# Modulated trunk: latent attention, gated delta-rule mixer and convolutional feed-forward sublayers

A Trainium2 kernel in Tile, and a series of changes to it. Each change is traced through the code, then its result is given.

The kernel runs four sublayers in turn over 512 tokens of width 1024, keeping the residual stream in the four `xs` tiles and forming most large products from high and low F32R parts accumulated in PSUM. In `odd`, `projs` yields a 16-column block and then one projected 128-column block at a time in the order of `ORDER`; each block is convolved or gated on the scalar and vector engines, and generators such as `k_chain`, `q_chain`, `invert` and `y_chain` are advanced by `pump` after each block. A side generator applies the previous layer-norm affine and accumulates the modulation sums meanwhile, and `drain` finishes all generators before the four blocks of the recurrence. Large SBUF tiles and PSUM tiles come from tagged pools with the slot counts in `BUFS` and `ps`, and DRAM scratch carries per-head results between layouts. Waits are derived from tile accesses; `after` and `behind` add edges, and `manual_schedule` keeps the tensor engine in code order during the projections of `odd`.

## The inputs

The reference program's inputs, by name, type and shape:

~~~text
x: float32 [1, 512, 1024]
c: float32 [1, 1024]
e_mod_w: float32 [1, 1024, 3072]
e_mod_b: float32 [1, 3072]
e_w_in: float32 [1, 1024, 1476]
e_pool_w: float32 [1, 4, 128, 128]
e_pool_scale: float32 [1, 512]
e_kv_norm: float32 [1, 128]
e_w_uk: float32 [1, 8, 128, 64]
e_w_uv: float32 [1, 8, 128, 64]
e_w_out: float32 [1, 1024, 1024]
e_ln_g: float32 [1, 1024]
e_ln_b: float32 [1, 1024]
o_mod_w: float32 [1, 1024, 3072]
o_mod_b: float32 [1, 3072]
o_w_in: float32 [1, 1024, 4112]
o_conv_w: float32 [1, 4, 3072]
o_a_log: float32 [1, 8]
o_dt_bias: float32 [1, 8]
o_out_norm: float32 [1, 128]
o_w_out: float32 [1, 1024, 1024]
o_ln_g: float32 [1, 1024]
o_ln_b: float32 [1, 1024]
f_mod_w: float32 [2, 1024, 3072]
f_mod_b: float32 [2, 3072]
f_w_up: float32 [2, 1024, 5376]
f_conv_w: float32 [2, 3, 5376]
f_conv_b: float32 [2, 5376]
f_w_down: float32 [2, 2688, 1024]
f_ln_g: float32 [2, 1024]
f_ln_b: float32 [2, 1024]
~~~

## The kernel

This version passes the check below. Parts that the changes do not touch are left out, as marked.

~~~python
import math
from contextlib import ExitStack
import concourse.bass as bass
import concourse.tile as tile
from concourse import bass_utils, mybir
from concourse.masks import make_identity, make_lower_triangular, make_upper_triangular
from concourse._compat import with_exitstack
F32 = mybir.dt.float32
F32R = mybir.dt.float32r
AF = mybir.ActivationFunctionType
ALU = mybir.AluOpType
P = 128
S = 512
D = 1024
NB = S // P
KC = D // P
DFF = 2688
NF = DFF // P
ALPHA = 4.0 ** 0.25
LN_EPS = 1e-5
RMS_EPS = 1e-6
class Trunk:
    def __init__(self, ctx, tc, a, out, subs):
        self.tc, self.nc, self.a, self.out, self.subs = tc, tc.nc, a, out, subs
        pool = lambda name, **k: ctx.enter_context(tc.tile_pool(name=name, **k))
        self.const = pool("const", bufs=1)
        self.sm = pool("small", bufs=2)
        self.big = pool("big", bufs=1)
        self.psum = pool("psum", bufs=5, space=bass.MemoryType.PSUM)
        self.dram = pool("scratch", bufs=1, space=bass.MemoryType.DRAM)
        self.uid = 0
        self.started = None
        self.hold = None
        self.gens = []
        self.parts = {}
        self.turns = {}
        self.made = None
    def nm(self, s):
        self.uid += 1
        return f"{s}_{self.uid}"
    def after(self, inst, prev):
        self.tc.add_manual_dep(inst.ins, prev.ins.name, mybir.DependencyInfo(mybir.DependencyClass.NoSync, mybir.DependencyReason.DATA), reason="order")
    def behind(self, inst, prev):
        self.tc.add_manual_dep(inst.ins, prev.ins.name, mybir.DependencyInfo(mybir.DependencyClass.Sync, mybir.DependencyReason.DATA), reason="order")
    def go(self, gen, rate=1):
        item = [gen, rate]
        self.gens.append(item)
        return item
    def pump(self, n=1):
        for _ in range(n):
            for item in list(self.gens):
                for _ in range(item[1]):
                    if next(item[0], self) is self:
                        self.gens.remove(item)
                        break
    def drain(self):
        while self.gens:
            self.pump()
    BUFS = {"wr": 3, "wh": 5, "wl": 5, "h4": 8, "g4": 14, "t": 5, "c": 5, "x": 4, "xn": 2, "gate": 1, "mr": 2, "acc": 1}
    def b(self, tag, shape, dt=F32):
        return self.big.tile(shape, dt, tag=tag, name=self.nm(tag), bufs=self.BUFS[tag])
    def s(self, shape, tag, dt=F32, bufs=2):
        return self.sm.tile(shape, dt, tag=tag, name=self.nm(tag), bufs=bufs)
    def ps(self, tag="chain"):
        return self.psum.tile([P, 512], F32, tag=tag, name=self.nm(tag), bufs={"main": 4, "chain": 3, "side": 1}[tag])
    def split(self, src, shape, htag, ltag, lo_eng=None):
        nc = self.nc
        hi, lo = self.b(htag, shape, F32R), self.b(ltag, shape, F32R)
        nc.scalar.activation(hi, src, AF.Copy)
        (lo_eng or nc.vector).tensor_tensor(lo, src, hi.bitcast(F32), op=ALU.subtract)
        return hi, lo
    def mm3(self, ps, l, r, start, stop):
        mm = self.nc.tensor.matmul
        inst = mm(ps, l[0], r[0], start=start, stop=False)
        mm(ps, l[0], r[1], start=False, stop=False)
        mm(ps, l[1], r[0], start=False, stop=stop)
        return inst
    def load_w(self, src, c0, n=P, lo_eng=None, tags=("wh", "wl")):
        raw = self.b("wr", [P, KC, n])
        self.nc.sync.dma_start(raw, src[:, c0:c0 + n].rearrange("(k p) n -> p k n", p=P))
        return self.split(raw, [P, KC, n], *tags, lo_eng)
    def load_rows(self, src, r0, tags=("wh", "wl"), lo_eng=None):
        raw = self.b("wr", [P, D])
        self.nc.sync.dma_start(raw, src[r0:r0 + P, :])
        return self.split(raw, [P, D], *tags, lo_eng)
    FIRST = 5
    ORDER = [(t[0], int(t[1])) for t in ("g0 g1 g2 g3 g4 k0 k1 k2 k3 k4 k5 k6 k7 q0 q1 q2 q3 g5 "
                                         "q4 q5 q6 q7 v0 v1 v2 v3 v4 v5 v6 v7 g6 g7").split()]
    QUIET = [("q", 5), ("q", 6), ("q", 7), ("v", 0)]
    YS = [("v", 1), ("v", 3), ("v", 5), ("v", 7)]
    def tiles(self, kind):
        if kind == "f":
            return [(n * P, P) for f in range(NF) for n in (f, NF + f)]
        if kind == "o":
            col = {"g": 3 * D, "k": D, "q": 0, "v": 2 * D}
            return [(4 * D, 16)] + [(col[k] + n * P, P) for k, n in self.ORDER]
        return [(1152, P), (1280, P), (1408, 68), (1024, P)] + [(512 + j * P, P) for j in range(4)] + [(j * P, P) for j in (3, 2, 1, 0)]
    def prefetch(self, i, lo_eng=None):
        self.pre = []
        if i < len(self.subs):
            kind, l = self.subs[i]
            src = self.a[{"e": "e_w_in", "o": "o_w_in", "f": "f_w_up"}[kind]][l]
            self.pre = [self.load_w(src, *t, lo_eng) for t in self.tiles(kind)[:self.FIRST]]
    TURN = {0: 2, 2: 3}
    def proj(self, ps, w, h, cols=slice(0, S), ks=range(KC)):
        for k in ks:
            inst = self.mm3(ps[:, cols], [t[:, k, :] for t in w], [t[k // 2][:, k % 2, cols] for t in h], k == 0, k == KC - 1)
        return inst
    def projs(self, src, tiles, h, start=None, lo_eng=None):
        nc = self.nc
        first = self.FIRST if start is None else 4
        ws, pss = [], []
        if start is None:
            ws = self.pre
            pss = [self.ps("main" if n < 4 else "side") for n in range(first)]
            for n, (t, w, p) in enumerate(zip(tiles, ws, pss)):
                inst = self.proj(p[:t[1]], w, h, slice(0, S // 2))
                if n in self.TURN:
                    self.after(self.turns[self.TURN[n]], inst)
            self.turns = {}
        else:
            done = [0] * first
            made = 0
            next(start)
            for b, nk in enumerate(self.BLOCKS):
                made += nk
                for t in tiles[len(ws):min(first, len(ws) + 2)]:
                    ws.append(self.load_w(src, *t, nc.gpsimd))
                    pss.append(self.ps("main" if len(pss) < 4 else "side"))
                todo = list(enumerate(zip(tiles, ws, pss)))
                late = b == len(self.BLOCKS) - 2
                if late:
                    next(start)
                for n, (t, w, p) in todo:
                    self.proj(p[:t[1]], w, h, ks=range(done[n], made))
                    done[n] = made
                if not late and b + 1 < len(self.BLOCKS):
                    next(start)
        AHEAD = 3 if self.kind == "o" else 2
        eng = lambda n: lo_eng[n] if isinstance(lo_eng, list) else lo_eng
        ahead = [self.load_w(src, *t, eng(first + n)) for n, t in enumerate(tiles[first:first + AHEAD])]
        for t, w, p in zip(tiles, ws, pss):
            if start is None:
                self.proj(p[:t[1]], w, h, slice(S // 2, S))
            yield p[:t[1]]
        for n in range(first, len(tiles)):
            m = tiles[n][1]
            p = self.ps("main")
            self.proj(p[:m], ahead.pop(0), h)
            if n + AHEAD < len(tiles):
                ahead.append(self.load_w(src, *tiles[n + AHEAD], eng(n + AHEAD)))
            yield p[:m]
    def load_x(self, tb, t, c):
        self.nc.sync.dma_start(t, self.a["x"][0, tb * P:(tb + 1) * P, c])
        return t
    def columns(self, parts, name):
        nc = self.nc
        st = self.s([P, P], "stage")
        inst = nc.gpsimd.memset(st, 0.0)
        if self.started is not None:
            self.after(inst, self.started)
        r = 0
        for ap, n in parts:
            nc.sync.dma_start(st[r:r + n, :], ap)
            r += n
        p = self.ps()
        nc.tensor.transpose(p[:, :P], st, self.ident)
        o = self.const.tile([P, r], F32, name=name)
        nc.vector.tensor_copy(o[:, :r], p[:, :r])
        return o
    def setup(self):
        nc, a, c = self.nc, self.a, self.const
        self.xs = [self.b("x", [P, D]) for _ in range(NB)]
        self.ident = c.tile([P, P], F32, name="ident")
        make_identity(nc, self.ident)
        self.junk = c.tile([P, P], F32, name="junk")
        nc.vector.memset(self.junk, 1.0)
        self.ones = c.tile([P, P], F32R, name="ones")
        nc.vector.tensor_copy(self.ones, self.junk)
        self.mhalf = c.tile([P, 32], F32, name="mhalf")
        nc.vector.memset(self.mhalf, -0.5)
        self.cs = self.columns([(a["c"][0].rearrange("(k p) -> k p", p=P), KC)], "cs")
        nc.scalar.activation(self.cs[:, :KC], self.cs[:, :KC], AF.Silu)
        kind, l = self.subs[0]
        self.pc0 = self.columns([(a[kind + "_mod_b"][l, 0:2 * D].rearrange("(r p) -> r p", p=P), 16)], "pc0")
        nc.vector.tensor_scalar(self.pc0[:, KC:], self.pc0[:, KC:], 1.0, None, op0=ALU.add)
    def params(self):
        a = self.a
        parts = []
        for i, (kind, l) in enumerate(self.subs):
            parts.append((a[kind + "_mod_b"][l, 0:2 * D].rearrange("(r p) -> r p", p=P), 16))
            parts.append((a[kind + "_ln_g"][l].rearrange("(r p) -> r p", p=P), 8))
            parts.append((a[kind + "_ln_b"][l].rearrange("(r p) -> r p", p=P), 8))
        self.pc = self.columns(parts, "pc")
    def mod_acc(self, i, j):
        nc = self.nc
        kind, l = self.subs[i]
        w = self.a[kind + "_mod_w"][l]
        kind = self.kind
        acc = self.b("acc", [P, D])
        for k in range(KC):
            c = self.cs[:, k:k + 1]
            n = D if kind == "f" else 512
            for q in range(D // n):
                part = acc[:, q * n:(q + 1) * n]
                raw = self.b("g4" if kind == "f" else "mr", [P, n])
                nc.sync.dma_start(raw, w[k * P:(k + 1) * P, j * D + q * n:j * D + (q + 1) * n])
                if self.mod_off_dve:
                    r = part if k == 0 else raw
                    inst = nc.scalar.activation(r, raw, AF.Copy, scale=c)
                    if k:
                        nc.gpsimd.tensor_tensor(part, part, r, op=ALU.add)
                    elif self.hold is not None:
                        self.after(inst, self.hold)
                elif k == 0:
                    nc.vector.tensor_scalar(part, raw, c, None, op0=ALU.mult)
                else:
                    nc.vector.scalar_tensor_tensor(part, raw, c, part, op0=ALU.mult, op1=ALU.add)
            yield
        return acc
    def mod_cols(self, i, j):
        nc = self.nc
        acc = yield from self.mod_acc(i, j)
        yield
        o = self.s([P, KC], f"modc{j}")
        for q in range(2):
            self.sum_rows(acc[:, q * 512:(q + 1) * 512], o[:, 4 * q:4 * q + 4])
            yield
        nc.vector.tensor_tensor(o, o, self.pc[:, 32 * i + 8 * j:32 * i + 8 * j + 8], op=ALU.add)
        return o
    def sum_rows(self, acc, out, tag="side"):
        n = out.shape[1]
        p = self.ps(tag)
        for k in range(n):
            self.nc.tensor.transpose(p[:, k * P:(k + 1) * P], acc[:, k * P:(k + 1) * P], self.ident)
        self.nc.vector.tensor_reduce(out, p[:, :n * P].rearrange("p (k n) -> p k n", n=P), op=ALU.add, axis=mybir.AxisListType.X)
    def mod_gb(self, i):
        nc = self.nc
        sc = yield from self.mod_cols(i, 1)
        sh = yield from self.mod_cols(i, 0)
        G = self.s([P, KC], "G")
        nc.vector.tensor_scalar(G, sc, 1.0, None, op0=ALU.add)
        B = sh
        if i > 0:
            c0 = 32 * (i - 1) + 16
            B = self.s([P, KC], "B")
            nc.vector.tensor_tensor(B, self.pc[:, c0 + 8:c0 + 16], G, op=ALU.mult)
            nc.vector.tensor_tensor(B, B, sh, op=ALU.add)
            nc.vector.tensor_tensor(G, G, self.pc[:, c0:c0 + 8], op=ALU.mult)
        self.GB = (G, B)
    def mod_gate(self, i):
        nc = self.nc
        kind, l = self.subs[i]
        acc = yield from self.mod_acc(i, 2)
        for q in range(2):
            row, part = self.b("mr", [1, 512]), acc[0:1, q * 512:(q + 1) * 512]
            nc.sync.dma_start(row, self.a[kind + "_mod_b"][l:l + 1, 2 * D + q * 512:2 * D + (q + 1) * 512])
            nc.gpsimd.tensor_tensor(part, part, row, op=ALU.add)
        g = self.b("gate", [P, D])
        for h in range(2):
            part = acc[:, h * 512:(h + 1) * 512]
            hi, lo = self.b("mr", [P, 512], F32R), self.b("mr", [P, 512], F32R)
            nc.scalar.activation(hi, part, AF.Copy)
            nc.gpsimd.tensor_tensor(lo, part, hi.bitcast(F32), op=ALU.subtract)
            yield
            p = self.ps("side")
            nc.tensor.matmul(p, self.ones, hi, start=True, stop=False)
            nc.tensor.matmul(p, self.ones, lo, start=False, stop=True)
            nc.scalar.activation(g[:, h * 512:(h + 1) * 512], p, AF.Copy)
        self.gate = g
    def side(self, i):
        yield from self.affine(i)
        yield from self.mod_gate(i)
        if i == 0:
            self.params()
        if i + 1 < len(self.subs):
            yield from self.mod_gb(i + 1)
    def new_h(self):
        return ([self.b("h4", [P, 2, S], F32R) for _ in range(4)], [self.b("h4", [P, 2, S], F32R) for _ in range(4)])
    def make_h(self, tb, xn, h):
        nc = self.nc
        G, B = self.GB
        cols = slice(tb * P, (tb + 1) * P)
        for q in range(2):
            p = self.ps()
            for c in range(4):
                k = 4 * q + c
                self.turned = nc.tensor.transpose(p[:, c * P:(c + 1) * P], xn[:, k * P:(k + 1) * P], self.ident)
                self.turns.setdefault(tb, self.turned)
            t = p.rearrange("p (c n) -> p c n", n=P)
# ... lines 291 to 300 left out
    BLOCKS = (2, 2, 1, 1, 1, 1)
# ... lines 302 to 352 left out
    def residual(self, tb, q, ps, x=None):
        nc = self.nc
        c = slice(q * 512, (q + 1) * 512)
        if tb not in self.parts:
            self.parts[tb] = (self.s([P, 2, 6], "st", bufs=5), [])
        st, xs = self.parts[tb]
        if x is None:
            x = self.xs[tb][:, c]
        nc.vector.tensor_tensor(ps, ps, self.gate[:, c], op=ALU.mult)
        nc.vector.scalar_tensor_tensor(x, x, ALPHA, ps, op0=ALU.mult, op1=ALU.add)
        nc.vector.bn_stats(st[:, q, :], x)
        xs.append(x)
# ... lines 365 to 392 left out
    def load_ln(self, i, *tags):
        kind, l = self.subs[i]
        self.lng, self.lnb = (self.b(t, [P, D]) for t in tags)
        for t, n in ((self.lng, "_ln_g"), (self.lnb, "_ln_b")):
            self.nc.sync.dma_start(t, self.a[kind + n][l:l + 1, :].partition_broadcast(P))
    def affine(self, i):
        if i > 0:
            self.load_ln(i - 1, "gate", "acc")
            for n, x in enumerate(self.xs):
                inst = self.nc.gpsimd.tensor_tensor(x, x, self.lng, op=ALU.mult)
                if n == 0:
                    self.behind(inst, self.hold or self.made)
                yield
                self.nc.gpsimd.tensor_tensor(x, x, self.lnb, op=ALU.add)
                yield
    def ffn(self, i, l, h):
# ... lines 409 to 415 left out
        for (c0, _), p in zip(tiles, self.projs(a["f_w_up"][l], tiles, h, self.begin)):
# ... lines 417 to 419 left out
            for k in (1, 2):
                nc.vector.scalar_tensor_tensor(t[:, k:], p[:, :S - k], cw[:, 2 * NF * (2 - k) + n:2 * NF * (2 - k) + n + 1],
                                               t[:, k:], op0=ALU.mult, op1=ALU.add)
            av.append(t)
            if len(av) == 2:
                f = n - NF
                nc.scalar.activation(av[0], av[0], AF.Silu)
                nc.vector.tensor_tensor(gs[f // 2][:, f % 2, :], av[0], av[1], op=ALU.mult)
                av = []
                self.pump()
        self.drain()
        hn = self.new_h() if i + 1 < len(self.subs) else None
        pss = [[self.ps(("chain", "side", "main")[max(0, 2 * tb + q - 2) if 2 * tb + q < 4 else 2]) for q in range(2)] for tb in range(NB)]
        LAST = 5
        def mms(tb, q, f, w, g):
            return self.mm3(pss[tb][q], [t[:, f % 2, tb * P:(tb + 1) * P] for t in g],
                            [t[:, q * 512:(q + 1) * 512] for t in w], f == 0, f == NF - 1)
        late = []
        for j in range(len(gs)):
            n = min(2, NF - 2 * j)
            tag = ("wh", "wl") if j == 0 else ("h4", "h4") if j < len(gs) - 3 else ("g4", "g4")
            g = self.split(gs[j][:, :n, :], [P, n, S], *tag)
            for f in range(2 * j, 2 * j + n):
                w = self.load_rows(a["f_w_down"][l], f * P, ("wh", "wl") if f <= NF - LAST else ("g4", "g4"))
                if f < NF - LAST:
                    for tb in range(NB):
                        for q in range(2):
                            mms(tb, q, f, w, g)
                else:
                    late.append((f, w, g))
        self.prefetch(i + 1)
        turned = []
        for tb in range(NB):
            for q in range(2):
                for f, w, g in late:
                    inst = mms(tb, q, f, w, g)
                    if tb > 1 and hn is not None and (q, f) == (0, late[2][0]):
                        self.after(inst, turned[tb - 2])
            self.epilogue(i, tb, pss[tb], hn)
            turned.append(self.turned)
        return hn
    def run(self):
        self.setup()
        h = self.new_h()
        for i, (kind, l) in enumerate(self.subs):
            self.begin = self.start(h) if i == 0 else None
            self.kind = kind
            self.mod_off_dve = kind != "f"
            self.hold = None
            h = {"e": self.even, "o": self.odd, "f": self.ffn}[kind](i, l, h)
    def out_proj(self, i, wsrc, lhs):
        kept = self.BUFS["wh"]
        pss = {}
        def mms(tb, q, f, start, stop):
            return self.mm3(pss[tb][q], lhs(tb, f), [t[:, q * 512:(q + 1) * 512] for t in w[f]], start, stop)
# ... lines 475 to 506 left out
        def load(q, g, *tags):
            raw = self.b("wr", [P, 2, 512])
            self.nc.sync.dma_start(raw, wsrc[2 * g * P:(2 * g + 2) * P, q * 512:(q + 1) * 512].rearrange("(k p) n -> p k n", p=P))
            return self.split(raw, [P, 2, 512], *tags)
        def mms(tb, q, f, w):
            return self.mm3(pss[tb][q], lhs(tb, f), [t[:, f % 2, :] for t in w[f // 2]], f == 0, f == KC - 1)
# ... lines 513 to 535 left out
    def even(self, i, l, h):
        nc, a = self.nc, self.a
        mm, tr = nc.tensor.matmul, nc.tensor.transpose
        NEG = -1e30
        PAD = 16
# ... lines 541 to 562 left out
        def topk():
            for tb in range(1, NB):
                acc = mb[tb]
                for r in range(16):
                    m8 = self.s([P, 8], "m8")
                    nc.vector.max(m8, acc)
                    nc.vector.match_replace(acc, m8, acc, -3e38)
                    if r % 8 == 7:
                        yield
                nc.vector.tensor_scalar(acc, acc, -2e38, NEG, op0=ALU.is_gt, op1=ALU.mult)
# ... lines 573 to 624 left out
        def keys():
            for j in range(4):
                p = self.ps()
                mm(p, wk[:, 2 * j:2 * j + 2, :], cknT, start=True, stop=True)
                nc.scalar.activation(kT[j // 2][:, j % 2, :], p, AF.Copy)
                yield
            for tb in range(NB):
                p = self.ps()
                mm(p, cknT[:, tb * P:(tb + 1) * P], wv, start=True, stop=True)
                nc.scalar.activation(vs[tb // 2][:, tb % 2, :], p, AF.Copy)
                yield
# ... lines 636 to 646 left out
        TT = ("main", "chain", "chain", "chain")
        LT = ("main", "main", "chain", "chain")
# ... lines 649 to 737 left out
    def odd(self, i, l, h):
        nc, a = self.nc, self.a
        win = a["o_w_in"][l]
        H = 8
        mm, tr = nc.tensor.matmul, nc.tensor.transpose
        def k1(name, n=P):
            return self.s([P, n], name, bufs=1)
        def bc(ap, n):
            return ap.unsqueeze(2).to_broadcast([P, ap.shape[1], n])
        def over(ap, m):
            return ap.unsqueeze(1).to_broadcast([P, m, ap.shape[1]])
# ... lines 749 to 755 left out
        NH = NB * H
# ... lines 757 to 766 left out
        dram = lambda name, shape: self.dram.tile(shape, F32, name=name)
# ... lines 768 to 770 left out
        put = lambda d, hd, t: nc.sync.dma_start(d[:, :, hd * P:(hd + 1) * P].rearrange("t p d -> p t d"), t)
        def gate(hd, p):
            gt = self.b("t", [P, S])
            inst = nc.scalar.activation(gt, p, AF.Silu)
            if self.exp is not None:
                self.after(inst, self.exp)
            nc.sync.dma_start(og_d[hd], gt)
            return inst
        def scalars(ba, silu):
            p = self.ps()
            for tb in range(NB):
# ... lines 782 to 809 left out
            rh, rl = (t[0] for t in self.rows)
            nc.scalar.activation(rh, p[:H], AF.Copy)
            nc.vector.tensor_tensor(rl, p[:H], rh.bitcast(F32), op=ALU.subtract)
            p = self.ps()
            for n, m in enumerate((up, low, self.ones.bitcast(F32))):
                mm(p[:, NH * n:NH * n + NH], m, g, start=True, stop=True)
            nc.vector.tensor_copy(gc, p[:, :NH])
            inst = nc.scalar.activation(ex, p[:, :3 * NH], AF.Exp)
            self.after(inst, silus[-1])
            self.exp = inst
            nc.vector.tensor_scalar(t1, bz, 0.0, None, op0=ALU.is_ge)
            nc.vector.tensor_tensor(beta, t1, be, op=ALU.max)
            nc.vector.tensor_scalar(t1, be, 1.0, None, op0=ALU.add)
            nc.vector.reciprocal(t1, t1)
            nc.vector.tensor_tensor(beta, beta, t1, op=ALU.mult)
        def decays(heads):
            for hd in heads:
                p = self.ps()
                for n, r in enumerate(self.rows):
                    mm(p, sel[:, hd, :], r[0], start=n == 0, stop=n == 1)
                nc.vector.tensor_tensor(v4(p), v4(p), bc(hcol(gc, hd), P), op=ALU.subtract)
                nc.scalar.activation(p, p, AF.Abs)
                inst = nc.scalar.activation(dec(hd), v4(p), AF.Exp, scale=-1.0)
                self.after(inst, self.exp)
                self.exp = inst
        def conv(c0, p, out=None):
            n = c0 // P
            t = self.b("t", [P, S])
            nc.scalar.activation(t, p, AF.Identity, scale=cw[:, 72 + n:73 + n])
            for k in (1, 2, 3):
                nc.vector.scalar_tensor_tensor(t[:, k:], p[:, :S - k], cw[:, 24 * (3 - k) + n:24 * (3 - k) + n + 1], t[:, k:], op0=ALU.mult, op1=ALU.add)
            late.append(lambda: nc.scalar.activation(t if out is None else out, t, AF.Silu))
            return t
        def silu():
            for fn in late:
                inst = fn()
                self.after(inst, self.exp)
                if self.hold is None:
                    self.hold = inst
            late.clear()
        def tok_major(src):
            p = self.ps()
            for tb in range(NB):
                tr(pc(p, tb), pc(src, tb), self.ident)
            return p
        def sumsq(p, ss, hd):
            for tb in range(NB):
                nc.scalar.activation(self.junk, pc(p, tb), AF.Square, accum_out=ss[:, tb * H + hd:tb * H + hd + 1])
        pairs = lambda n: [self.b("g4", [P, 2, NB, P]) for _ in range(n)]
        one = lambda t, hd: t[hd // 2][:, hd % 2, :, :]
        row = lambda t: t.rearrange("p t s -> p (t s)")
        kT, dect, At, qT, Yt = pairs(4), pairs(4), pairs(4), [], []
        kh, qh = lambda hd: row(one(kT, hd)), lambda hd: row(one(qT, hd))
        dec, A, Y = lambda hd: one(dect, hd), lambda hd: one(At, hd), lambda hd: one(Yt, hd)
        def k_chain(hd):
            for _ in range(3 if hd < 2 else 2):
                yield
            p = tok_major(kh(hd))
            sumsq(p, ssk, hd)
            rsqrt(rk, ssk, hd)
            kd = self.b("c", [P, NB, P])
            nc.vector.tensor_tensor(kd, v4(p), bc(hcol(er, hd), P), op=ALU.mult)
            put(kd_d, hd, kd)
            nc.gpsimd.tensor_tensor(hcol(rb, hd), hcol(rk, hd), hcol(beta, hd), op=ALU.mult)
            nc.gpsimd.tensor_tensor(hcol(br2, hd), hcol(rb, hd), hcol(rk, hd), op=ALU.mult)
            yield
            p = self.ps()
            for tb in range(NB):
                mm(pc(p, tb), pc(kh(hd), tb), pc(kh(hd), tb), start=True, stop=True)
            for tb in range(NB):
                nc.vector.scalar_tensor_tensor(A(hd)[:, tb, :], pc(p, tb), br2[:, tb * H + hd:tb * H + hd + 1], dec(hd)[:, tb, :], op0=ALU.mult, op1=ALU.mult)
            nc.sync.dma_start(a_d[hd].rearrange("t c s -> c t s"), A(hd))
        def rsqrt(out, ss, hd):
            nc.vector.tensor_scalar(hcol(out, hd), hcol(ss, hd), RMS_EPS, None, op0=ALU.add)
            nc.gpsimd.tensor_tensor(hcol(out, hd), hcol(out, hd), self.mhalf[:, :NB], op=ALU.pow)
        def v_chain(hd, v):
            yield
            yield
            p = tok_major(v)
            vb = self.b("c", [P, NB, P])
            nc.vector.tensor_tensor(vb, v4(p), bc(hcol(rb, hd), P), op=ALU.mult)
            put(vb_d, hd, vb)
        def q_chain(hd):
            yield
            yield
            sumsq(tok_major(qh(hd)), ssq, hd)
            rsqrt(fq, ssq, hd)
            yield
            p = self.ps()
            for tb in range(NB):
                mm(pc(p, tb), pc(kh(hd), tb), pc(qh(hd), tb), start=True, stop=True)
            at = self.b("c", [P, NB, P])
            nc.vector.tensor_tensor(at, v4(p), dec(hd), op=ALU.mult)
            nc.gpsimd.tensor_tensor(at, at, over(up, NB), op=ALU.mult)
            put(at_d, hd, at)
        def invert():
            ad = a_d.rearrange("h t c s -> (h t) c s")
            As = self.b("xn", [P, 32, 32])
            Xs = self.b("xn", [P, 32, 32])
            for q in range(NB):
                r = slice(32 * q, 32 * q + 32)
                nc.sync.dma_start(As[r], ad[:, r, r])
            nc.vector.memset(Xs, 0.0)
            nc.vector.memset(Xs.rearrange("p i j -> p (i j)")[:, ::33], 1.0)
            for j in range(31):
                n, m = 31 - j, j + 1
                t = self.b("c", [P, 256])
                tv = t[:, :n * m].rearrange("p (i k) -> p i k", k=m)
                nc.vector.tensor_tensor(tv, As[:, j + 1:, j:j + 1].to_broadcast([P, n, m]), Xs[:, j:j + 1, :m].to_broadcast([P, n, m]), op=ALU.mult)
                nc.vector.tensor_tensor(Xs[:, j + 1:, :m], Xs[:, j + 1:, :m], tv, op=ALU.subtract)
                if j % 10 == 9:
                    yield
            nc.vector.tensor_copy(As, Xs.rearrange("p i j -> p j i"))
            nc.sync.dma_start(x_d.rearrange("q b i j -> (q b) i j"), Xs)
            nc.sync.dma_start(xt_d.rearrange("q b i j -> (q b) i j"), As)
        Xc = []
        def y_chain(pr):
            if pr == 0:
                Xc.append(self.b("xn", [P, NH, 32]))
                for q in range(NB):
                    nc.sync.dma_start(Xc[0][32 * q:32 * q + 32], x_d[q].rearrange("b i j -> i b j"))
            Yt.extend(pairs(1))
            nc.gpsimd.memset(Yt[pr], 0.0)
            A, y = (t[pr].rearrange("p e t s -> p (e t) s") for t in (At, Yt))
            blocks = range(2 * NB)
            for q in range(NB):
                r = slice(32 * q, 32 * q + 32)
                nc.sync.dma_start(y[r, :, r], xt_d[q, 2 * NB * pr:2 * NB * (pr + 1)].rearrange("b i j -> i b j"))
            yield
            p = self.ps()
            for n in blocks:
                c = y[:, n, :].rearrange("p (a b c) -> p a b c", b=2, c=32)[:, :, 1, :]
                mm(p[:, 64 * n:64 * n + 64], A[:, n, :], c, start=True, stop=True)
            s1 = self.b("c", [P, 2 * NB, 2, 32])
            nc.scalar.activation(s1, p.rearrange("p (n a c) -> p n a c", a=2, c=32), AF.Copy)
            yield
            p = self.ps()
            for a, r in ((0, slice(0, 32)), (1, slice(64, 96))):
                for n in blocks:
                    mm(p[r, 32 * n:32 * n + 32], Xc[0][r, 2 * NB * pr + n, :], s1[r, n, a, :], start=True, stop=True)
            for a, r in ((0, slice(0, 32)), (1, slice(64, 96))):
                nc.vector.tensor_scalar(y[r, :, 64 * a + 32:64 * a + 64], p[r, :2 * P].rearrange("p (n c) -> p n c", c=32), -1.0, None, op0=ALU.mult)
            yield
            p, q = self.ps(), self.ps()
            c64 = lambda p, n: p[:64, n * 64:(n + 1) * 64]
            w64 = lambda p: p[:64, :].rearrange("p (n s) -> p n s", s=64)
            for n in blocks:
                tr(c64(p, n), y[:64, n, :64], self.ident[:64, :64])
            for n in blocks:
                mm(c64(q, n), A[64:, n, :64], y[64:, n, 64:], start=True, stop=True)
            x64, z64 = (self.b("c", [64, 2 * NB, 64]) for _ in range(2))
            nc.scalar.activation(x64, w64(p), AF.Copy)
            nc.scalar.activation(z64, w64(q), AF.Copy, scale=-1.0)
            yield
            p = self.ps()
            for n in blocks:
                mm(c64(p, n), x64[:, n, :], z64[:, n, :], start=True, stop=True)
            nc.scalar.activation(y[:64, :, 64:], w64(p), AF.Copy)
        silus, late, self.exp, self.rows = [], [], None, ([], [])
        sel = self.b("xn", [H, H, P], F32R)
        nc.vector.tensor_copy(sel, self.ident[:H, :H].unsqueeze(2).to_broadcast([H, H, P]))
        lo = [nc.gpsimd] * (len(self.ORDER) + 1)
        for kind, n in self.QUIET:
            lo[1 + self.ORDER.index((kind, n))] = nc.vector
        side, todo = None, []
        with self.tc.manual_schedule(engines={mybir.EngineType.PE}):
            out = self.projs(win, self.tiles("o"), h, self.begin, lo)
            ba = self.b("c", [16, S])
            nc.scalar.activation(ba, next(out), AF.Copy)
            for kind, hd in self.ORDER:
                p = next(out)
                if kind == "g":
                    silus.append(gate(hd, p))
                    if hd == 0:
                        todo = scalars(ba, silus[0])
                        next(todo)
                    elif hd == 4:
                        for _ in todo:
                            pass
                elif kind == "k":
                    conv(D + hd * P, p, kh(hd))
                    if hd < 3:
                        decays(range(3 * hd, min(H, 3 * hd + 3)))
                    if hd > 1:
                        silu()
                    if hd == 2:
                        side = self.go(self.side(i))
                    self.go(k_chain(hd))
                elif kind == "q":
                    if hd % 2 == 0:
                        qT += pairs(1)
                    conv(hd * P, p, qh(hd))
                    silu()
                    self.go(q_chain(hd))
                    if hd in (0, 6):
                        side[1] = hd // 6
                    if hd == 2:
                        self.go(invert())
                    if hd == 7:
                        nc.vector.scalar_tensor_tensor(c2, br2, -1.0, eg, op0=ALU.mult, op1=ALU.mult)
                else:
                    v = conv(2 * D + hd * P, p)
                    silu()
                    self.go(v_chain(hd, v))
                    if hd == 3:
                        nc.vector.tensor_scalar(fq, fq, P ** -0.5, None, op0=ALU.mult)
                if (kind, hd) in self.YS:
                    self.go(y_chain(self.YS.index((kind, hd))))
                self.pump()
        self.drain()
        state = self.b("acc", [P, H, P])
        ys = {}
        def load(d, tag, tb):
            t = self.b(tag, [P, H, P])
            src = d[:, :, tb * P:(tb + 1) * P].rearrange("h p s -> p h s") if d is og_d else d[tb].rearrange("p (h d) -> p h d", d=P)
            nc.sync.dma_start(t, src)
            return t
        def step(tb, grp, vb, kd, at):
            late = tb >= 2
            ps = lambda: self.ps("chain" if late else "main")
            hs = range(4 * grp, 4 * grp + 4)
            gs = slice(4 * grp, 4 * grp + 4)
            cs = slice(tb * P, (tb + 1) * P)
            col = lambda t, hd: t[:, tb * H + hd:tb * H + hd + 1]
            st, R = state[:, gs, :], vb[:, gs, :]
            if tb > 0:
                p = ps()
                for n, hd in enumerate(hs):
                    mm(pc(p, n), kh(hd)[:, cs], st[:, n, :], start=True, stop=True)
                for n, hd in enumerate(hs):
                    nc.vector.scalar_tensor_tensor(R[:, n, :], pc(p, n), col(c2, hd), R[:, n, :], op0=ALU.mult, op1=ALU.add)
                p = ps()
                o = self.b("c", [P, 4, P])
                for n, hd in enumerate(hs):
                    mm(pc(p, n), qh(hd)[:, cs], st[:, n, :], start=True, stop=True)
                for n, hd in enumerate(hs):
                    nc.scalar.activation(o[:, n, :], pc(p, n), AF.Copy, scale=col(eg, hd))
                yield
            p = ps()
            for n, hd in enumerate(hs):
                mm(pc(p, n), Y(hd)[:, tb, :], R[:, n, :], start=True, stop=True)
            vp = self.b("c", [P, 4, P])
            nc.scalar.activation(vp, v4(p), AF.Copy)
            yield
            if tb < NB - 1:
                p = ps()
                for n, hd in enumerate(hs):
                    mm(pc(p, n), kd[:, hd, :], vp[:, n, :], start=True, stop=True)
                for n, hd in enumerate(hs):
                    if tb > 0:
                        nc.vector.scalar_tensor_tensor(st[:, n, :], st[:, n, :], col(el, hd), pc(p, n), op0=ALU.mult, op1=ALU.add)
                if tb == 0:
                    nc.vector.tensor_copy(st, v4(p))
            p = ps()
            for n, hd in enumerate(hs):
                mm(pc(p, n), at[:, hd, :], vp[:, n, :], start=True, stop=True)
            if tb > 0:
                nc.vector.tensor_tensor(R, o, v4(p), op=ALU.add)
            else:
                nc.vector.tensor_copy(R, v4(p))
            yield
        def out_norm(tb, o, og):
            ss = self.s([P, H], "oss")
            for hd in range(H):
                nc.scalar.activation(self.junk, o[:, hd, :], AF.Square, accum_out=ss[:, hd:hd + 1])
            f = fq[:, tb * H:(tb + 1) * H]
            nc.vector.tensor_tensor(ss, ss, f, op=ALU.mult)
            nc.vector.tensor_tensor(ss, ss, f, op=ALU.mult)
            nc.vector.tensor_scalar(ss, ss, 1.0 / P, RMS_EPS, op0=ALU.mult, op1=ALU.add)
            nc.gpsimd.tensor_tensor(ss, ss, self.mhalf[:, :H], op=ALU.pow)
            nc.vector.tensor_tensor(ss, ss, f, op=ALU.mult)
            yield
            nc.vector.tensor_tensor(o, o, bc(ss, P), op=ALU.mult)
            yield
            tag = "h4" if tb == 1 else "g4"
            yh, yl = self.b(tag, [P, KC, P], F32R), self.b(tag, [P, KC, P], F32R)
            for q in range(2):
                p = self.ps()
                for n in range(4):
                    tr(pc(p, n), o[:, 4 * q + n, :], self.ident)
                t, hi, lo = (u[:, 4 * q:4 * q + 4, :] for u in (og, yh, yl))
                nc.vector.scalar_tensor_tensor(t, v4(p), cw[:, 96:97], t, op0=ALU.mult, op1=ALU.mult)
                nc.scalar.activation(hi, t, AF.Copy)
                nc.vector.tensor_tensor(lo, t, hi.bitcast(F32), op=ALU.subtract)
            ys[tb] = (yh, yl)
        first = self.out_proj(i, a["o_w_out"][l], lambda tb, f: [t[:, f, :] for t in ys[tb]])
        ld = lambda tb: [load(d, tag, tb) for d, tag in ((vb_d, "h4"), (kd_d, "h4"), (at_d, "h4"), (og_d, "xn"))]
        nxt = ld(0)
        steps = KC
        for tb in range(NB):
            vb, kd, at, og = nxt
            gens = [step(tb, grp, vb, kd, at) for grp in range(2)]
            if tb < NB - 1:
                nxt = ld(tb + 1)
            for _ in range(3 if tb else 2):
                for gen in gens:
                    next(gen)
                    self.pump()
                    if 1 in ys and steps:
                        steps -= 1
                        next(first)
            self.go(out_norm(tb, vb, og))
        self.drain()
        for _ in first:
            pass
        return self.hn
_INS = ["x", "c", "e_mod_w", "e_mod_b", "e_w_in", "e_pool_w", "e_pool_scale", "e_kv_norm", "e_w_uk", "e_w_uv", "e_w_out",
        "e_ln_g", "e_ln_b", "o_mod_w", "o_mod_b", "o_w_in", "o_conv_w", "o_a_log", "o_dt_bias", "o_out_norm", "o_w_out",
        "o_ln_g", "o_ln_b", "f_mod_w", "f_mod_b", "f_w_up", "f_conv_w", "f_conv_b", "f_w_down", "f_ln_g", "f_ln_b"]
@with_exitstack
def trunk_kernel(ctx: ExitStack, tc: tile.TileContext, a, out, subs=(("e", 0), ("f", 0), ("o", 0), ("f", 1))):
    Trunk(ctx, tc, a, out, subs).run()
def kernel(**inputs):
    import numpy as _np
    import concourse.bacc as _bacc
    from concourse.bass_utils import run_bass_kernel_spmd as _run
    nc = _bacc.Bacc("TRN2", target_bir_lowering=False, num_devices=1)
    arrays, aps = {}, {}
    for name in _INS:
        arr = _np.ascontiguousarray(inputs[name])
        arrays[f"in_{name}_dram"] = arr
        aps[name] = nc.dram_tensor(f"in_{name}_dram", arr.shape, mybir.dt.from_np(arr.dtype), kind="ExternalInput").ap()
    out = nc.dram_tensor("out_0_dram", (1, S, D), F32, kind="ExternalOutput").ap()
# ... lines 1133 to 1137 left out
~~~

## The check

Each version is built for the chip and then run in the instruction-level simulator with its race detector on. The run must end, and the outputs must be finite and agree with the reference within bounds. A version can fail by a data race (a PSUM bank conflict among them), a semaphore race, a deadlock, NaN or inf, wrong values, a read of memory that it has not written, or a refusal by the build. The simulator fills memory that was never written with NaN and refuses most reads of bytes that still belong to an earlier tile. Tile gives a tile its slot at its first write; tiles of one tag take their slots in the order in which the code first writes them, while other ready work may be reordered; a deadlock over slots is found when the kernel is built.

## Change 1, to the kernel above

~~~diff
--- before.py
+++ after.py
@@ -84,10 +84,10 @@
         self.nc.sync.dma_start(raw, src[r0:r0 + P, :])
         return self.split(raw, [P, D], *tags, lo_eng)
     FIRST = 5
-    ORDER = [(t[0], int(t[1])) for t in ("g0 g1 g2 g3 g4 k0 k1 k2 k3 k4 k5 k6 k7 q0 q1 q2 q3 g5 "
-                                         "q4 q5 q6 q7 v0 v1 v2 v3 v4 v5 v6 v7 g6 g7").split()]
-    QUIET = [("q", 5), ("q", 6), ("q", 7), ("v", 0)]
-    YS = [("v", 1), ("v", 3), ("v", 5), ("v", 7)]
+    ORDER = [(t[0], int(t[1])) for t in ("g0 g1 g2 g3 g4 k0 k1 k2 k3 k4 k5 k6 k7 q0 q1 q2 q3 g5 g6 "
+                                         "q4 q5 q6 q7 v0 v1 v2 v3 v4 v5 v6 v7 g7").split()]
+    QUIET = [("q", 4), ("q", 5), ("q", 6)]
+    YS = [("q", 6), ("q", 7), ("v", 1), ("v", 2)]
     def tiles(self, kind):
         if kind == "f":
             return [(n * P, P) for f in range(NF) for n in (f, NF + f)]
@@ -827,8 +827,8 @@
                 p = self.ps()
                 for n, r in enumerate(self.rows):
                     mm(p, sel[:, hd, :], r[0], start=n == 0, stop=n == 1)
-                nc.vector.tensor_tensor(v4(p), v4(p), bc(hcol(gc, hd), P), op=ALU.subtract)
-                nc.scalar.activation(p, p, AF.Abs)
+                for tb in range(NB):
+                    nc.vector.tensor_scalar(pc(p, tb), pc(p, tb), hcol(gc, hd)[:, tb:tb + 1], 0.0, op0=ALU.subtract, op1=ALU.abs_max)
                 inst = nc.scalar.activation(dec(hd), v4(p), AF.Exp, scale=-1.0)
                 self.after(inst, self.exp)
                 self.exp = inst
@@ -986,6 +986,8 @@
                     elif hd == 4:
                         for _ in todo:
                             pass
+                    elif hd == 6:
+                        side[1] = 1
                 elif kind == "k":
                     conv(D + hd * P, p, kh(hd))
                     if hd < 3:
@@ -1001,8 +1003,8 @@
                     conv(hd * P, p, qh(hd))
                     silu()
                     self.go(q_chain(hd))
-                    if hd in (0, 6):
-                        side[1] = hd // 6
+                    if hd == 0:
+                        side[1] = 0
                     if hd == 2:
                         self.go(invert())
                     if hd == 7:
~~~

The change moves g6 ahead of q4, starts the four y_chain generators earlier, resets QUIET and the side rate points, and fuses the subtract and Abs in decays into per-block tensor_scalar calls. Two things are to be checked: whether each Yt memset gets a "g4" slot whose release does not depend on that memset, and whether invert traces its x_d and xt_d writes before y_chain reads them.

The "g4" tag has 14 slots. `kT`, `dect` and `At` take 12, and `qT` adds one tile at each of q0, q2, q4 and q6. A `q_chain` reads `dec(hd)` on its fourth pump: q1's falls at g5 and frees `dect[0]` for `qT[2]`, q3's falls at q4 and frees `dect[1]` for `qT[3]`. At q6 four `kT`, four `qT`, four `At`, `dect[2]` and `dect[3]` fill all 14.

The pump of q6 starts `y_chain(0)`, whose `nc.gpsimd.memset(Yt[pr], 0.0)` needs another slot. `kT` and `qT` live until `step`, and an `At` is freed only by its own y_chain. The next to go is `dect[2]`, last read by q5's `at` product behind q5's matmuls in v0's pump. `manual_schedule` puts y_chain(0)'s matmuls on `Yt[0]` earlier, in q7's pump. The memset waits for `dect[2]`, that for q5's matmuls, those for y_chain's matmuls, and those for the memset.

`invert` traces its writes at g6, before q6, so the second place holds; the circle at "g4" is a deadlock.

Verdict: it deadlocks.

Result: the version deadlocked.

~~~text
DeadlockException: Deadlock detected!
Tile mr_1300_7303 (needed by I-7305, InstActivation from kernel.py::263) is waiting for a slot of tag 'mr' of pool 'big' (bufs=2); all of that tag's slots are held by mr_1288_7224, mr_1289_7225.
Tile g4_1191_6585 (needed by I-6586, InstMemset from kernel.py::932) is waiting for a slot of tag 'g4' of pool 'big' (bufs=14); all of that tag's slots are held by g4_1087_6006, g4_1104_6133, g4_1169_6462, g4_1185_6554, g4_974_5086, g4_975_5087, g4_976_5088, g4_977_5089, g4_980_5092, g4_981_5093, g4_982_5094, g4_983_5095, g4_984_5096, g4_985_5097.
Tile wh_1236_6908 (needed by I-6910, InstActivation from kernel.py::69) is waiting for a slot of tag 'wh' of pool 'big' (bufs=5); all of that tag's slots are held by wh_1175_6506, wh_1183_6550, wh_1194_6618, wh_1207_6701, wh_1220_6796.
[cut]
~~~

## Change 2, to the kernel above

~~~diff
--- before.py
+++ after.py
@@ -827,26 +827,24 @@
                 p = self.ps()
                 for n, r in enumerate(self.rows):
                     mm(p, sel[:, hd, :], r[0], start=n == 0, stop=n == 1)
-                nc.vector.tensor_tensor(v4(p), v4(p), bc(hcol(gc, hd), P), op=ALU.subtract)
-                nc.scalar.activation(p, p, AF.Abs)
+                for tb in range(NB):
+                    nc.vector.tensor_scalar(pc(p, tb), pc(p, tb), hcol(gc, hd)[:, tb:tb + 1], 0.0, op0=ALU.subtract, op1=ALU.abs_max)
                 inst = nc.scalar.activation(dec(hd), v4(p), AF.Exp, scale=-1.0)
                 self.after(inst, self.exp)
                 self.exp = inst
-        def conv(c0, p, out=None):
+        def conv_silu(c0, p, out=None):
             n = c0 // P
             t = self.b("t", [P, S])
             nc.scalar.activation(t, p, AF.Identity, scale=cw[:, 72 + n:73 + n])
             for k in (1, 2, 3):
                 nc.vector.scalar_tensor_tensor(t[:, k:], p[:, :S - k], cw[:, 24 * (3 - k) + n:24 * (3 - k) + n + 1], t[:, k:], op0=ALU.mult, op1=ALU.add)
-            late.append(lambda: nc.scalar.activation(t if out is None else out, t, AF.Silu))
-            return t
-        def silu():
-            for fn in late:
-                inst = fn()
-                self.after(inst, self.exp)
-                if self.hold is None:
-                    self.hold = inst
-            late.clear()
+            inst = nc.scalar.activation(t if out is None else out, t, AF.Silu)
+            late.append(inst)
+            return t if out is None else inst
+        def behind_exp():
+            late[:] = late[-1:]
+            while late:
+                self.after(late.pop(), self.exp)
         def tok_major(src):
             p = self.ps()
             for tb in range(NB):
@@ -972,7 +970,7 @@
         for kind, n in self.QUIET:
             lo[1 + self.ORDER.index((kind, n))] = nc.vector
         side, todo = None, []
-        with self.tc.manual_schedule(engines={mybir.EngineType.PE}):
+        if True:
             out = self.projs(win, self.tiles("o"), h, self.begin, lo)
             ba = self.b("c", [16, S])
             nc.scalar.activation(ba, next(out), AF.Copy)
@@ -986,33 +984,35 @@
                     elif hd == 4:
                         for _ in todo:
                             pass
+                    elif hd == 6:
+                        side[1] = 1
                 elif kind == "k":
-                    conv(D + hd * P, p, kh(hd))
+                    inst = conv_silu(D + hd * P, p, kh(hd))
                     if hd < 3:
                         decays(range(3 * hd, min(H, 3 * hd + 3)))
-                    if hd > 1:
-                        silu()
-                    if hd == 2:
+                    if hd == 0:
+                        self.hold = inst
+                    if hd == 1:
                         side = self.go(self.side(i))
                     self.go(k_chain(hd))
                 elif kind == "q":
                     if hd % 2 == 0:
                         qT += pairs(1)
-                    conv(hd * P, p, qh(hd))
-                    silu()
+                    conv_silu(hd * P, p, qh(hd))
                     self.go(q_chain(hd))
-                    if hd in (0, 6):
-                        side[1] = hd // 6
+                    if hd == 0:
+                        side[1] = 0
                     if hd == 2:
                         self.go(invert())
                     if hd == 7:
                         nc.vector.scalar_tensor_tensor(c2, br2, -1.0, eg, op0=ALU.mult, op1=ALU.mult)
                 else:
-                    v = conv(2 * D + hd * P, p)
-                    silu()
+                    v = conv_silu(2 * D + hd * P, p)
                     self.go(v_chain(hd, v))
                     if hd == 3:
                         nc.vector.tensor_scalar(fq, fq, P ** -0.5, None, op0=ALU.mult)
+                if kind != "g" and (kind, hd) not in self.ORDER[5:7]:
+                    behind_exp()
                 if (kind, hd) in self.YS:
                     self.go(y_chain(self.YS.index((kind, hd))))
                 self.pump()
~~~

The change issues each Silu directly after its convolution, moves the hold and side start points, fuses the Abs in decays, and removes manual_schedule from the tensor engine. Two things are to be checked: whether the "g4" first-write order of kT[1] and dect[3] agrees with the edge placing k2's Silu behind self.exp, and whether PSUM slots still resolve without a fixed matmul order.

`inst = conv_silu(D + hd * P, p, kh(hd))` traces k2's Silu ahead of `decays` for heads 6 and 7. That Silu is the first write of `kT[1]`, and head 6's Exp is the first write of `dect[3]`. Both are "g4" tiles, so the Silu has to precede head 6's Exp. For k2, `behind_exp()` keeps `late[-1:]`, that same Silu, and places it after `self.exp`, by now head 7's Exp; each Exp is placed after the one before. The Silu waits for Exp 7, Exp 7 for Exp 6, and Exp 6 for the Silu. Slots of "g4" are free; the order alone closes the circle.

PSUM then fills. "chain" has three slots: the `p` of heads 6 and 7 keep two, their Exp never running. The third goes to `k_chain(0)`'s second `p`, whose reader first writes `At[0]`, later in "g4" order. The transposes of k1's `tok_major` get none, and no matmul order changes that. The `t` tiles of k2 to k6, whose Silus never run, likewise take all five "t" slots, and k7's convolution stops.

Verdict: it deadlocks.

Result: the version deadlocked.

~~~text
DeadlockException: Deadlock detected!
Tile chain_1054_5740 (needed by I-5741, InstMatmult from kernel.py::851) is waiting for a slot of tag 'chain' of pool 'psum' (bufs=3); all of that tag's slots are held by chain_1039_5621, chain_1040_5629, chain_1053_5729.
Tile t_1079_5941 (needed by I-5942, InstActivation from kernel.py::838) is waiting for a slot of tag 't' of pool 'big' (bufs=5); all of that tag's slots are held by t_1038_5615, t_1045_5669, t_1052_5723, t_1062_5803, t_1071_5877.
Tile main_1120_6198 (needed by I-6199, InstMatmult from kernel.py::74) is waiting for a slot of tag 'main' of pool 'psum' (bufs=4); all of that tag's slots are held by main_1075_5910, main_1083_5974, main_1092_6038, main_1100_6101.
[cut]
~~~

## Change 3, to the kernel above

~~~diff
--- before.py
+++ after.py
@@ -1022,7 +1022,8 @@
         def load(d, tag, tb):
             t = self.b(tag, [P, H, P])
             src = d[:, :, tb * P:(tb + 1) * P].rearrange("h p s -> p h s") if d is og_d else d[tb].rearrange("p (h d) -> p h d", d=P)
-            nc.sync.dma_start(t, src)
+            for hs in (slice(0, 4), slice(4, H)) if tb == 0 and d is not og_d else (slice(0, H),):
+                nc.sync.dma_start(t[:, hs, :], src[:, hs, :])
             return t
         def step(tb, grp, vb, kd, at):
             late = tb >= 2
~~~

The change splits the first block's loads from vb_d, kd_d and at_d into two DMAs of four heads each. Two things are to be checked: whether every reader of vb, kd and at waits for the DMA that fills the heads it reads, and whether t[:, hs, :] and src[:, hs, :] name the same heads and together cover all H of them.

For `tb == 0` and a source other than `og_d`, the loop takes `slice(0, 4)` and `slice(4, H)`. In `step`, group 0 or 1 reads `vb[:, gs, :]` with `gs` equal to 0:4 or 4:8, and `kd[:, hd, :]` and `at[:, hd, :]` for the same four heads; `out_norm` reads all of `vb`. The DMA page of the Trainium skill states that DMAs on one queue need not complete in issue order. Each half is a recorded write to the same tile `t`, so a reader waits for every DMA whose bytes it touches. The tile still takes one "h4" slot, at its first half.

The destination is `[P, H, P]`, and `d[tb].rearrange("p (h d) -> p h d", d=P)` has the same shape. One `hs` indexes the second axis of both, so head h goes to head h. The halves hold four heads each, and 4 + 4 is `H` = 8, without gap or overlap. Other loads use `slice(0, H)`, the whole tile as before.

Verdict: it passes the check.

Result: the version passed the check.

## Change 4, on top of change 3

~~~diff
--- before.py
+++ after.py
@@ -87,7 +87,7 @@
     ORDER = [(t[0], int(t[1])) for t in ("g0 g1 g2 g3 g4 k0 k1 k2 k3 k4 k5 k6 k7 q0 q1 q2 q3 g5 "
                                          "q4 q5 q6 q7 v0 v1 v2 v3 v4 v5 v6 v7 g6 g7").split()]
     QUIET = [("q", 5), ("q", 6), ("q", 7), ("v", 0)]
-    YS = [("v", 1), ("v", 3), ("v", 5), ("v", 7)]
+    YS = [("v", 1), ("v", 3), ("v", 5), ("v", 6)]
     def tiles(self, kind):
         if kind == "f":
             return [(n * P, P) for f in range(NF) for n in (f, NF + f)]
@@ -205,7 +205,7 @@
                 part = acc[:, q * n:(q + 1) * n]
                 raw = self.b("g4" if kind == "f" else "mr", [P, n])
                 nc.sync.dma_start(raw, w[k * P:(k + 1) * P, j * D + q * n:j * D + (q + 1) * n])
-                if self.mod_off_dve:
+                if self.mod_off_dve and (kind == "e" or q):
                     r = part if k == 0 else raw
                     inst = nc.scalar.activation(r, raw, AF.Copy, scale=c)
                     if k:
@@ -884,7 +884,8 @@
             nc.gpsimd.tensor_tensor(hcol(out, hd), hcol(out, hd), self.mhalf[:, :NB], op=ALU.pow)
         def v_chain(hd, v):
             yield
-            yield
+            if hd < H - 2:
+                yield
             p = tok_major(v)
             vb = self.b("c", [P, NB, P])
             nc.vector.tensor_tensor(vb, v4(p), bc(hcol(rb, hd), P), op=ALU.mult)
@@ -917,7 +918,7 @@
                 tv = t[:, :n * m].rearrange("p (i k) -> p i k", k=m)
                 nc.vector.tensor_tensor(tv, As[:, j + 1:, j:j + 1].to_broadcast([P, n, m]), Xs[:, j:j + 1, :m].to_broadcast([P, n, m]), op=ALU.mult)
                 nc.vector.tensor_tensor(Xs[:, j + 1:, :m], Xs[:, j + 1:, :m], tv, op=ALU.subtract)
-                if j % 10 == 9:
+                if j % 5 == 4:
                     yield
             nc.vector.tensor_copy(As, Xs.rearrange("p i j -> p j i"))
             nc.sync.dma_start(x_d.rearrange("q b i j -> (q b) i j"), Xs)
@@ -986,14 +987,13 @@
                     elif hd == 4:
                         for _ in todo:
                             pass
+                        side = self.go(self.side(i))
                 elif kind == "k":
                     conv(D + hd * P, p, kh(hd))
                     if hd < 3:
                         decays(range(3 * hd, min(H, 3 * hd + 3)))
                     if hd > 1:
                         silu()
-                    if hd == 2:
-                        side = self.go(self.side(i))
                     self.go(k_chain(hd))
                 elif kind == "q":
                     if hd % 2 == 0:
@@ -1001,8 +1001,6 @@
                     conv(hd * P, p, qh(hd))
                     silu()
                     self.go(q_chain(hd))
-                    if hd in (0, 6):
-                        side[1] = hd // 6
                     if hd == 2:
                         self.go(invert())
                     if hd == 7:
@@ -1011,6 +1009,8 @@
                     v = conv(2 * D + hd * P, p)
                     silu()
                     self.go(v_chain(hd, v))
+                    if hd == 0:
+                        side[1] = 2
                     if hd == 3:
                         nc.vector.tensor_scalar(fq, fq, P ** -0.5, None, op0=ALU.mult)
                 if (kind, hd) in self.YS:
~~~

The change starts side at g4 with new rates, computes half of mod_acc on the vector engine in odd, shortens the last v_chain waits, yields more often in invert, and moves the last y_chain to v6. Two things are to be checked: whether affine's in-place writes to xs are ordered correctly while self.hold is None, and whether invert traces its x_d and xt_d writes before y_chain reads them.

`run` sets `self.hold = None` before each sublayer, and `or self.made` is the fallback for that state. `silu`, first called at k2, fills `self.hold`, so affine's first multiply, at g4, takes its Sync edge from `self.made`. That edge only adds to the waits derived from tile accesses: ffn's `residual` wrote `x`, affine rewrites the same tile with `lng` and `lnb`, and odd's `residual` reads it later. Affine's eight yields run from g4's pump to k6's, so its writes are traced well before `out_proj`.

`invert`, queued at q2, yields after j = 4, 9, 14, 19, 24 and 29. Its seven resumptions fall at q2, q3, g5, q4, q5, q6 and q7, the last tracing both writes. `y_chain(0)` starts at v1, so its loads wait for them.

At v6 "g4" holds four `kT`, four `qT`, three `Yt` and `At[1]` to `At[3]`, 14 in all. `y_chain(1)`, begun at v3, last reads `At[1]` in v6's pump, ahead of `y_chain(3)` in `gens`, so `Yt[3]` needs no later work. v6's and v7's transposes now fall in the pumps of v7 and g6, each after its own Silu. In v7's pump `y_chain(3)`'s `s1` is the sixth "c" tile, but `y_chain(1)` reads `x64` and `z64` earlier in that pump.

Verdict: it passes the check.

Result: the version passed the check.

## Change 5, on top of change 4

~~~diff
--- before.py
+++ after.py
@@ -205,7 +205,7 @@
                 part = acc[:, q * n:(q + 1) * n]
                 raw = self.b("g4" if kind == "f" else "mr", [P, n])
                 nc.sync.dma_start(raw, w[k * P:(k + 1) * P, j * D + q * n:j * D + (q + 1) * n])
-                if self.mod_off_dve and (kind == "e" or q):
+                if self.mod_off_dve:
                     r = part if k == 0 else raw
                     inst = nc.scalar.activation(r, raw, AF.Copy, scale=c)
                     if k:
@@ -1001,6 +1001,8 @@
                     conv(hd * P, p, qh(hd))
                     silu()
                     self.go(q_chain(hd))
+                    if hd in (0, 6):
+                        side[1] = hd // 6
                     if hd == 2:
                         self.go(invert())
                     if hd == 7:
~~~

The change returns both halves of mod_acc in odd to the scalar and GPSIMD engines, and pauses side from q0 until q6. Two things are to be checked: whether nothing traced during the pause needs the "acc" or "mr" slots that side then holds, and whether side resumes with a nonzero rate so that drain finishes it before state takes "acc".

`side` starts at g4, spends its first eight pumps in affine, and at k7 takes the one "acc" slot and traces `k` = 0 of `mod_acc`. `side[1] = hd // 6` gives 0 at q0 and 1 at q6, so the pumps of q0, q1, q2, q3, g5, q4 and q5 pass it by. Across them it keeps "acc"; both "mr" tiles of `k` = 0 already have their only reader traced, the Copy into `part`. The pause traces projections ("wr", "wh", "wl", "main"), convolutions and a gate ("t"), key and query chains ("c", "g4", "chain") and `invert` ("xn", "c"). None of them asks for "acc" or "mr".

At q6 and q7 `side` traces `k` = 1 and 2, and `side[1] = 2` at v0 doubles the rate. `k` = 7 falls at v2, the gate is complete at v3, and the first column sums fall at g6. The rate is still 2 at `self.drain()`, which pumps until `side` ends. `state = self.b("acc", [P, H, P])` comes after that, when `sum_rows` has traced the last read of "acc".

Verdict: it passes the check.

Result: the version passed the check.

## Change 6, to the kernel above

~~~diff
--- before.py
+++ after.py
@@ -445,8 +445,10 @@
                     for tb in range(NB):
                         for q in range(2):
                             mms(tb, q, f, w, g)
+                    self.pump()
                 else:
                     late.append((f, w, g))
+        self.drain()
         self.prefetch(i + 1)
         turned = []
         for tb in range(NB):
@@ -884,7 +886,8 @@
             nc.gpsimd.tensor_tensor(hcol(out, hd), hcol(out, hd), self.mhalf[:, :NB], op=ALU.pow)
         def v_chain(hd, v):
             yield
-            yield
+            if hd < H - 2:
+                yield
             p = tok_major(v)
             vb = self.b("c", [P, NB, P])
             nc.vector.tensor_tensor(vb, v4(p), bc(hcol(rb, hd), P), op=ALU.mult)
@@ -911,13 +914,14 @@
                 nc.sync.dma_start(As[r], ad[:, r, r])
             nc.vector.memset(Xs, 0.0)
             nc.vector.memset(Xs.rearrange("p i j -> p (i j)")[:, ::33], 1.0)
+            yield
             for j in range(31):
                 n, m = 31 - j, j + 1
                 t = self.b("c", [P, 256])
                 tv = t[:, :n * m].rearrange("p (i k) -> p i k", k=m)
                 nc.vector.tensor_tensor(tv, As[:, j + 1:, j:j + 1].to_broadcast([P, n, m]), Xs[:, j:j + 1, :m].to_broadcast([P, n, m]), op=ALU.mult)
                 nc.vector.tensor_tensor(Xs[:, j + 1:, :m], Xs[:, j + 1:, :m], tv, op=ALU.subtract)
-                if j % 10 == 9:
+                if j in (9, 16, 23):
                     yield
             nc.vector.tensor_copy(As, Xs.rearrange("p i j -> p j i"))
             nc.sync.dma_start(x_d.rearrange("q b i j -> (q b) i j"), Xs)
~~~

The change adds pump and drain calls to the down projection of ffn, removes one yield from v_chain for the last two heads, and moves the yields in invert. Two things are to be checked: whether the earlier v_chain transposes and vb tiles fit the fixed matmul order and the "c" slots, and whether invert traces its x_d and xt_d writes before y_chain reads them.

In `ffn`, `self.drain()` before `hn` empties `gens`, and the printed lines from there to the new calls queue nothing, so those calls find an empty list. In `v_chain`, v6's transposes move to v7's pump and v7's to g6's. Each reads a `t` tile whose Silu was traced in its own iteration, and `rb` is traced by q1, so the fixed matmul order meets only earlier work. Each takes one "chain" slot, freed by the `vb` multiply that follows. For "c", v7's pump begins with y_chain(1)'s `x64` and `z64` and y_chain(2)'s `s1`; with the two `vb` tiles of v5 and v6 that is five of five, all read by code traced in that pump. In g6's pump `x64`, `z64`, `vb` and `s1` make four.

`invert` now yields after the memsets and after j = 9, 16 and 23. Its five resumptions fall at q2, q3, g5, q4 and q5, the last tracing the writes to `x_d` and `xt_d`. `y_chain(0)` is queued at v1, so its loads are traced later and wait for them.

Verdict: it passes the check.

Result: the version passed the check.
